# A change to a kernel

A Trainium2 kernel in raw Bass. Each change is traced through the code before it is run; then its result is given, and at the end why.

## The inputs

From the reference program:

~~~python
D_MODEL = 1024
BATCH = 1
SEQ = 256
DEPTH = 2
D_MIX = D_MODEL
HEAD_DIM = 64
A_HEADS = 6
A_DIM = A_HEADS * HEAD_DIM
IDX_HEADS = 4
IDX_DIM = 64
TOPK_MAX = 256
Q_BLOCK = 128
B_HEADS = 6
B_DK = 64
B_DV = 64
B_DIM = B_HEADS * B_DV
HGRN_CHUNK = 64
C_GROUPS = 4
C_DIM = D_MIX - A_DIM - B_DIM
C_GROUP_DIM = C_DIM // C_GROUPS
C_CHUNK = 128
ROPE_THETA = 10000.0
F_DENSE = 2816
N_EXPERTS = 8
TOP_K = 2
F_EXPERT = 3584
N_DENSE = (DEPTH + 1) // 2
N_MOE = DEPTH // 2
EPS = 1e-6
IN_WIDTHS = (A_DIM, HEAD_DIM, HEAD_DIM, IDX_HEADS * IDX_DIM, IDX_DIM, IDX_HEADS, B_HEADS * B_DK, B_HEADS * B_DK, B_HEADS * B_DV, B_HEADS * B_DV, 2 * C_DIM)
IN_DIM = sum(IN_WIDTHS)
NSA_HEADS = 6
NSA_KV_GROUPS = 2
NSA_REP = NSA_HEADS // NSA_KV_GROUPS
N_BRANCH = 3
CMP_LEN = 32
CMP_STRIDE = 16
CMP_HIDDEN = 2 * HEAD_DIM
SEL_BLOCK = 64
SEL_TOP_N = 16
WINDOW = 512
NSA_Q_BLOCK = 32
MLA_HEADS = 5
MLA_Q_RANK = 256
MLA_KV_RANK = 128
MLA_NOPE_DIM = 64
MLA_ROPE_DIM = 32
MLA_V_DIM = 64
def setup_inputs(seed=0):
    out = dict(first_inputs(seed))
    for name, value in second_inputs(seed + 1).items():
        if name != "x":
            out[name + "_2"] = value
    return out
def setup_inputs(seed=0):
    import zlib
    import numpy as np
    out = dict(_drawn_inputs(seed))
    spreads = {}
    factors = {'hgrn_out_norm': 5.238,
     'gmlp_vnorm_g': 7.005,
     'gmlp_vnorm_b': 5.12,
     'gmlp_b_s': 7.888,
     'ln1_gain_2': 2.981,
     'cmp_pos_k_2': 8.0,
     'cmp_pos_v_2': 11.847,
     'mla_q_norm_2': 8.0,
     'mla_kv_norm_2': 8.0,
     'ret_gn_gain_2': 6.437,
     'ln2_gain_2': 4.414}
    for name, (base, spread) in spreads.items():
        noise = np.random.default_rng([zlib.crc32(name.encode()), seed]).standard_normal(out[name].shape)
        drawn = base * np.exp(spread * noise) if base else spread * noise
        out[name] = __import__('jax').numpy.asarray(drawn.astype(out[name].dtype))
    for name, factor in factors.items():
        out[name] = (out[name] * factor).astype(out[name].dtype)
    return out
~~~

## The kernel

This version passes the check below. Parts that the changes do not touch are left out, as marked.

~~~python
from contextlib import ExitStack
import numpy as np
import concourse.bass as bass
from concourse import mybir
F32 = mybir.dt.float32
I32 = mybir.dt.int32
ALU = mybir.AluOpType
ACT = mybir.ActivationFunctionType
AX = mybir.AxisListType.X
P = 128
S = 256
D = 1024
KD = D // P
DEPTH = 2
# ... lines 15 to 19 left out
F_DENSE, F_EXPERT, D_FF, NE = 2816, 3584, 4096, 8
SLOTS, SLOT = 7, 4096
# ... lines 22 to 25 left out
def constants():
    parts = []
# ... lines 28 to 30 left out
    def add(name, a):
        a = np.asarray(a, np.float32)
        a = a.reshape(a.shape[0], -1)
        if a.shape[0] < P:
            a = np.concatenate([a, np.zeros((P - a.shape[0], a.shape[1]), np.float32)])
        CONST[name] = (sum(x.shape[1] for x in parts), a.shape[1])
        parts.append(a)
# ... lines 38 to 54 left out
    def rates(theta, dim, heads, at, width=P):
# ... lines 56 to 87 left out
def vector_rows():
    at = [0, 0, 0]
    for tile, name, rows in ((0, "c", 8), (0, "g_norm_mix", 16), (0, "g_norm_ffn", 16), (0, "g_final", 8),
# ... lines 91 to 94 left out
        VEC_LOADS.append((name, tile, at[tile], rows))
# ... lines 96 to 100 left out
vector_rows()
IN1 = [(0, 512), (512, 836), (836, 1220), (1220, 1604), (1604, 1988), (1988, 2372), (2372, 2884)]
IN2 = [(0, 512), (512, 1024), (1024, 1426), (1426, 1906), (1906, 2226), (2226, 2546), (2546, 2866)]
IN1_ORDER = (4, 3, 2, 1, 6, 0, 5)
# ... lines 105 to 112 stand in the diff
def expert_items(kind, g):
    return [(kind, g, b) for b in range(EXPERT_GROUPS[g][1] // 512)]
def stream_items():
    before = [("ada", 0, i) for i in range(4)]
    experts, after = [], []
    for layer in range(DEPTH):
        out = before
        for i in IN1_ORDER:
            if i == 5:
                out += [("ada", 0, 4), ("ada", 0, 5)] * (layer == 0) + [("gmlp", layer)]
            out.append(("in1", layer, i))
        if layer == 0:
# ... lines 125 to 137 stand in the diff
        experts += expert_items("egate", g) + expert_items("eup", g)
        if g:
            experts += expert_items("edown", g - 1)
    experts += expert_items("edown", n - 1)
    for layer in range(DEPTH):
# ... lines 143 to 145 left out
        for kind in ("sup", "sdown"):
            for i in range(n):
                after += [(kind, layer, i), (kind + "room", layer, i)]
    assert len(experts) % SLOTS == 0
    return before, experts, after
BEFORE, EXPERTS, AFTER = stream_items()
FIRST_EXPERT = len(BEFORE)
FIRST_AFTER = FIRST_EXPERT + NE * len(EXPERTS)
PLACE = {item: n for n, item in enumerate(BEFORE)}
# ... lines 155 to 158 left out
        self.known, self.names, self.last = known, {}, {}
    def up(self, engine, *name):
        self.last[engine] = self.last.get(engine, 0) + 1
        if name:
            assert (engine, *name) not in self.names, name
            self.names[(engine, *name)] = self.last[engine]
        return 1
    def at(self, engine, *name):
        if self.known is None:
            return 1
        return self.known[(engine, *name)]
    def now(self, engine):
        return self.last[engine]
def program(nc, given, out, known, stop=None, dumps=None):
    count = Counts(known)
    up, at, now = count.up, count.at, count.now
    with ExitStack() as ctx:
        def sb(name, shape, dt=F32):
            return ctx.enter_context(nc.sbuf_tensor(name, shape, dt))
        def sem(name):
            return ctx.enter_context(nc.semaphore(name))
# ... lines 180 to 183 left out
        xT = sb("xT", [P, KD, S])
        hT = sb("hT", [P, KD, S])
        mixT = sb("mixT", [P, KD, S])
        cond = sb("cond", [P, KD])
        mods = sb("mods", [P, DEPTH, 48])
# ... lines 189 to 193 left out
        acc = ctx.enter_context(nc.psum_tensor("acc", [P, 4, 512], F32))
        wrk = ctx.enter_context(nc.psum_tensor("wrk", [P, 4, 512], F32))
# ... lines 196 to 212 left out
            return vec[:, t, r + i:r + i + n]
        params_landed = sem("params_landed")
        landed = [sem(f"landed{i}") for i in range(SLOTS)]
        freed_by_pe = sem("freed_by_pe")
# ... lines 217 to 223 stand in the diff
        picked = sem("picked")
        pick_turned = sem("pick_turned")
        pick_ready = sem("pick_ready")
        gathered = sem("gathered")
        tokens_ready = sem("tokens_ready")
        rows_ready = sem("rows_ready")
        scattered = sem("scattered")
        share_added = sem("share_added")
# ... lines 232 to 237 stand in the diff
        first_picked = sem("first_picked")
# ... lines 239 to 245 stand in the diff
            kind = item[0]
# ... lines 247 to 255 stand in the diff
        for n, item in enumerate(BEFORE):
            note(n, item)
        before_experts = dict(counts)
        for i, item in enumerate(EXPERTS):
            note(FIRST_EXPERT + i, item)
        assert counts["pe"] - before_experts["pe"] == FREED
        counts["pe"] += FREED * (NE - 1)
        for i in range(SLOTS):
            s_, v_, d_ = free[FIRST_EXPERT + len(EXPERTS) - SLOTS + i]
            free[FIRST_AFTER - SLOTS + i] = (s_, v_ + d_ * (NE - 1), 0)
        for i, item in enumerate(AFTER):
            note(FIRST_AFTER + i, item)
        def free_of(n):
            return free[n][0], free[n][1]
        def freeing(item):
            assert free[PLACE[item]][0] is freed_by_pe
            return free[PLACE[item]][1]
        def slot_of(item):
            return ring[:, PLACE[item] % SLOTS, :]
        def w_cols(item, width):
            return slot_of(item)[:, 0:KD * width].rearrange("p (k f) -> p k f", k=KD)
        def by_rows(w):
            return w.rearrange("(k p) f -> p k f", p=P)
        g = given
        def loads(item):
# ... lines 281 to 284 left out
            if item[0] == "in2" and item[2] == 0:
                w = by_rows(g["w_in_2"][item[1]])
                v = w_cols(item, 512)
# ... lines 288 to 290 left out
            if kind in ("in1", "in2"):
                a, b = (IN1 if kind == "in1" else IN2)[item[2]]
                w = g["w_in" if kind == "in1" else "w_in_2"][item[1]]
                return [(w_cols(item, b - a), by_rows(w)[:, :, a:b])]
# ... lines 295 to 309 stand in the diff
                return [(v[:, :, h, :], w[:, :, h * (D_FF // 2) + S * item[2]:h * (D_FF // 2) + S * item[2] + S]) for h in range(2)]
            if kind == "sdown":
                v = s.rearrange("p (h t d) -> p h t d", h=2, t=2)
# ... lines 313 to 342 left out
        for n, item in enumerate(BEFORE):
# ... lines 344 to 348 left out
        for i, item in enumerate(AFTER):
# ... lines 350 to 352 left out
        def landing(item):
            n = PLACE[item]
            return landed[n % SLOTS], land[n]
# ... lines 356 to 364 left out
        x_landed, c_landed, rest_landed = sem("x_landed"), sem("c_landed"), sem("rest_landed")
# ... lines 366 to 379 left out
        def body_sync(sp):
# ... lines 381 to 383 left out
            for n, item in enumerate(BEFORE):
# ... lines 385 to 391 left out
                if n >= SLOTS:
                    sp.wait_ge(*free_of(n - SLOTS))
                for place, src in loads(item):
                    sp.dma_start(place, src).then_inc(landed[n % SLOTS], 16)
            if stop is None:
                sources = {"egate": g["moe_w_gate"], "eup": g["moe_w_up"], "edown": g["moe_w_down"]}
                def expert_load(item, n, which):
# ... lines 399 to 401 left out
                    if kind == "edown":
                        f += 512 * b
                        rows = 2 if w == 1024 else 1
                        sp.dma_start(ring[:, n % SLOTS, :].rearrange("p (b x) -> p b x", b=4 // rows),
                                     src[f:f + 512].rearrange("(b p j) d -> p b (j d)", p=P, j=rows)).then_inc(landed[n % SLOTS], 16)
# ... lines 407 to 430 left out
        accv = acc[:, :, :].rearrange("p b (h t) -> p (b h) t", t=S)
# ... lines 432 to 434 left out
        def settle(eng, name, s):
            eng.wait_ge(s, now(name))
# ... lines 437 to 561 left out
        def ada_dve(dve, l, i):
            item = ("ada", l, i)
            w = w_cols(item, 512)
            dve.wait_ge(*landing(item))
            n = 12 * l + i
            if n >= ADA_BY_PE + 2 and n not in LATE_ADA:
                dve.wait_ge(pe_done, at("pe", "ada", n - 2 - len(LATE_ADA) if n - 2 in LATE_ADA else n - 2))
            dst = ada_part(n)
            for k in range(KD):
                if k == 0:
                    ins = dve.tensor_scalar(dst, w[:, k, :], cond[:, k:k + 1], None, ALU.mult)
                else:
                    settle(dve, "dve", dve_done)
                    ins = dve.scalar_tensor_tensor(dst, w[:, k, :], cond[:, k:k + 1], dst, ALU.mult, ALU.add)
                if k < KD - 1:
                    ins.then_inc(dve_done, up("dve"))
                else:
                    ins.then_inc(freed_by_dve, 1)
        def ada_bank(n):
            return wrk[:, 2, 0:48] if n in LATE_ADA else wrk[:, 3, 64 * (n // 12):64 * (n // 12) + 48]
        def ada_pe(pe, l, i):
            n = 12 * l + i
            pe.wait_ge(freed_by_dve, n + 1 - ADA_BY_PE)
            for j in range(4):
                mm = pe.matmul(ada_bank(n)[:, 4 * i + j:4 * i + j + 1], ada_part(n)[:, j * P:(j + 1) * P], ones[:, 0:1],
                               start=True, stop=True)
            mm.then_inc(pe_done, up("pe", "ada", n))
# ... lines 589 to 593 left out
        def ada_end_dve(dve, l, first, last):
            dve.wait_ge(pe_done, at("pe", "ada", 12 * l + last))
            a, b = 4 * first, 4 * last + 4
            dve.tensor_tensor(mods[:, l, a:b], ada_bank(12 * l + last)[:, a:b], columns("b_ada", 48 * l + a, b - a), ALU.add)\
               .then_inc(dve_done, up("dve", "mods", l, last))
            settle(dve, "dve", dve_done)
            if l and first != 4:
                gain_dve(dve, l, 0 if first == 0 else 1)
# ... lines 602 to 624 left out
        def keep_busy_pe(pe, n, bank=acc):
# ... lines 626 to 792 left out
        Z = lambda o, *shape: carve(SCR, o, *shape)
# ... lines 794 to 847 left out
        def att_pe(pe, tag, branches, beside=lambda u: None, late=()):
# ... lines 849 to 860 left out
        def att_dve(dve, tag, branches, beside=lambda u: None):
# ... lines 862 to 909 left out
        def att_act(act, tag, branches, beside=lambda u: None):
# ... lines 911 to 1137 left out
        def kv_pe(pe, l, a):
# ... lines 1139 to 1145 left out
            for t in range(2):
                for turn in range(2):
                    for h in range(2):
                        r = HD * ((h + turn) % 2)
                        mm = pe.matmul(acc[HD * h:HD * h + HD, 2 + r // HD, S * t:S * t + S], r_kT[r:r + HD, 2 * a + t, HD * h:HD * h + HD],
                                       r_pick[4 * a + 2 * h + t][r:r + HD].rearrange("p b v -> p (b v)"), start=True, stop=True,
                                       skip_group_check=True)
# ... lines 1153 to 1257 left out
        def picks_pool(pool, l, a):
            if a == 0:
                pool.wait_ge(dve_done, at("dve", "index", l, 3))
# ... lines 1261 to 1263 left out
            else:
                pool.wait_ge(dve_done, at("dve", "band end", l) if l else at("dve", "mods", 0, 9))
# ... lines 1266 to 1283 left out
        def head_norm_dve(dve, l):
# ... lines 1285 to 1287 left out
            dve.wait_ge(pe_done, at("pe", "o sums", l))
# ... lines 1289 to 1293 left out
            for lo, hi in ((0, 2), (2, 3)):
                n = (hi - lo) * S
                dve.tensor_tensor(mixT[:, 3 + lo:3 + hi, :], r_o[:, lo:hi, :], wrk[:, 1 + lo // 2, 0:n].rearrange("p (a t) -> p a t", t=S), ALU.mult)\
                   .then_inc(dve_done, up("dve", "b out", l) if lo else up("dve"))
        F_ACT = Z(0, 8, S)
        F_SIL = Z(2048, 4, S)
        def tile_base(kind, l):
            return {"dense": 0, "moe": F_DENSE // P, "mlp": F_DENSE // P + NE * UP_TILES + l * (D_FF // P)}[kind]
# ... lines 1302 to 1388 stand in the diff
            return lambda k: mods[:, l, o + k:o + k + 1]
        def gain_col(i):
            return lambda k: gain[:, i, k:k + 1]
        def residual_of(tag):
            return lambda k: (dve_done, at("dve", "residual", tag, k))
        def x_ready(l):
            return residual_of(("ffn", 0)) if l else (lambda k: (act_done, at("act", "x")))
# ... lines 1396 to 1453 left out
        def step1_act(act, l, step):
            n = number1(l, step)
            kind, _, name = step.partition(" ")
            if kind == "p":
                plan, i = plan1_place(l, name)
                if name == "bg0":
                    act.wait_ge(dve_done, at("dve", "index", l, 3))
# ... lines 1461 to 1475 left out
        def block1_pe(pe, l):
# ... lines 1477 to 1502 left out
            def beside(u):
                if u < 3:
                    kv_pe(pe, l, u)
                else:
                    inter_pe(pe, l, u - 3)
            att_pe(pe, tag, branches1(l), beside)
            items = out_items("out1", l)
# ... lines 1510 to 1522 left out
        def block1_act(act, l):
# ... lines 1524 to 1546 left out
            def beside(u):
                if u < 3:
                    kv_act(act, l, u)
# ... lines 1550 to 1590 left out
            def beside(u):
                if 2 <= u < 5:
                    states_dve(dve, l, u - 2)
                elif u == 5:
                    head_sum_dve(dve, l)
# ... lines 1596 to 1646 left out
        MOE = tile_base("moe", 0)
# ... lines 1648 to 1693 left out
                dve.tensor_tensor(m_cmp[2 + t], m_cmp[2 + t], K("before").rearrange("p (a b) -> p a b", a=NE), ALU.mult)\
# ... lines 1695 to 1746 left out
            dve.tensor_tensor(o_same, o_same, K("before").rearrange("p (a b) -> p a b", a=NE), ALU.mult).then_inc(ordered, 1)
# ... lines 1748 to 2368 left out
        STEPS_FIRST = ("p nq0", "p nq1", "p nq2", "p nkc", "p nvc", "p nks", "r nkc", "p nvs0", "p nvs1", "r nks", "p nkw",
                       "r nq0", "p nvw0", "r nq1", "p nvw1", "r nkw", "p ng0", "r nq2", "p ng1", "p cq0", "p cq1")
        BESIDE = (("p ckv", "p kpe"), ("p rq0", "sums"), ("p rq1", "r kpe"), ("p rq2", "r rq0"), ("p rk0", "r rq1"),
# ... lines 2372 to 2432 left out
        def steps_beside(u):
            first = len(STEPS_FIRST) + sum(len(steps) for steps in BESIDE[:u])
            return range(first, first + len(BESIDE[u])) if u < len(BESIDE) else ()
        def branches2(l):
            out = []
            for i, br, g_ in [(i, br, g_) for i in range(3) for br in range(3) for g_ in range(2)]:
# ... lines 2439 to 2447 left out
                out.append(dict(q=q, k=k, v=v, mask=K("cmp_hide") if br == 0 else K("causal"), kind="cmp" if br == 0 else "causal",
                                scale=float(HD) ** -0.5, gate=lambda t, c=3 * h + br: n_gate[:, t, c:c + 1], first=br == 0,
                                last=br == 2, head=2 * i + g_, p0=HD * (h % 2), place=mixT[HD * (h % 2):HD * (h % 2) + HD, h // 2, :],
# ... lines 2451 to 2462 left out
        UPPER = slice(HD, P)
# ... lines 2464 to 2466 left out
        def ret_pe(pe, l):
# ... lines 2468 to 2506 left out
            items = out_items("out2", l)
# ... lines 2508 to 2525 left out
        def ret_dve(dve, l):
            decay = slot_of(("decay", l))[:, 0:5 * 384].rearrange("p (h n) -> p h n", h=5)
            dve.wait_ge(*landing(("decay", l)))
            for h in range(5):
# ... lines 2530 to 2532 left out
                ins = dve.tensor_tensor(t_a[h % 4], wrk[:, h % 4, 0:384], decay[:, h, :], ALU.mult)
                if h < 4:
                    ins.then_inc(dve_done, up("dve", "decayed", l, h))
                else:
                    ins.then_inc(freed_by_dve, 1)
            parts = ((UPPER, slice(0, 1), wrk[UPPER, 2:3, 0:S]),
# ... lines 2539 to 2560 left out
        def late_norm_act(act, tag, x_ready, gain_of):
            for k in range(KD):
                act.wait_ge(*x_ready(k))
                act.activation(late_squares[:, k, :], xT[:, k, :], ACT.Square).then_inc(act_done, up("act", "squares", tag, k))
                act.activation(hT[:, k, :], xT[:, k, :], ACT.Identity, scale=gain_of(k), bias=0.0).then_inc(act_done, up("act", "h", tag, k))
            root_act(act, at("dve", "mean square", tag), ("root", tag), late_rstd)
        def late_norm_pe(pe, tag):
# ... lines 2568 to 2570 left out
            mm.then_inc(pe_done, up("pe", "sum of squares", tag))
        def late_norm_dve(dve, tag):
            dve.wait_ge(pe_done, at("pe", "sum of squares", tag))
            dve.tensor_scalar(late_rstd, wrk[:, 3, 0:S], 1.0 / D, EPS, ALU.mult, ALU.add).then_inc(dve_done, up("dve", "mean square", tag))
            inverse_root_dve(dve, ("root", tag), late_rstd)
            settle(dve, "dve", dve_done)
        N_UP = D_FF // 512
        ALL_ACTS = Z(0, 32, S)
        A4 = ALL_ACTS.rearrange("p (h a) s -> p h a s", h=2)
        z_sums = Z(8448, 2, 4, S)
        z_flat = Z(8448, 2, 1024)
# ... lines 2582 to 2591 stand in the diff
            kind, l, i = mlp_item(l, n)
            return kind + "room", l, i
        def up_blocks(l, i):
            v = slot_of(("sup", l, i)).rearrange("p (k h c) -> p k h c", k=KD, h=2)
            return {(a, b): v[:, 4 * a:4 * a + 4, b, :] for a in range(2) for b in range(2)}
        def down_blocks(l, i):
            v = slot_of(("sdown", l, i)).rearrange("p (h t b m x) -> p h t b m x", h=2, t=2, b=2, m=4)
            return {(a, b): v[:, a, :, b] for a in range(2) for b in range(2)}
        def weight_sum(l, n, i):
            v = slot_of(mlp_room(l, n))[:, (i - 1) * 1024:i * 1024]
# ... lines 2602 to 2612 left out
        def rise_fast_pe(pe, l, i):
            item = ("sup", l, i)
            raw = up_blocks(l, i)
            ts = {n: weight_sum(l, i, n) for n in (1, 2, 3, 4)}
            stationary = {1: raw[0, 0], 2: raw[1, 0], 3: raw[1, 1], 4: ts[4], 5: ts[1], 6: ts[2], 7: ts[3]}
            moving = {1: hT[:, 0:4, 0:P], 2: hT[:, 4:8, 0:P], 3: token_sums[:, 3], 4: hT[:, 4:8, P:S],
                      5: token_sums[:, 0], 6: token_sums[:, 1], 7: token_sums[:, 2]}
            pe.wait_ge(*landing(item))
            for o, x in enumerate(UP_ORDER):
                if i:
                    pe.wait_ge(combined, combined_at(l, i - 1) + LAST_READ[x])
# ... lines 2624 to 2639 left out
            mm.then_inc(freed_by_pe, 2)
        def fall_fast_pe(pe, l, i):
            raw = down_blocks(l, i)
            n = N_UP + i
            ts = {j: weight_sum(l, n, j) for j in (1, 2, 3, 4)}
            sums = act_sums(i)
            stationary = {1: raw[0, 0], 2: raw[1, 0], 3: raw[1, 1], 4: ts[4], 5: ts[1], 6: ts[2], 7: ts[3]}
            low, high = (A4[:, h, 2 * i:2 * i + 2, :] for h in range(2))
            moving = {1: low[:, :, 0:P], 2: high[:, :, 0:P], 3: sums[:, 3], 4: high[:, :, P:S], 5: sums[:, 0], 6: sums[:, 1], 7: sums[:, 2]}
            last = i == N_UP - 1
            pe.wait_ge(*landing(("sdown", l, i)))
            pe.wait_ge(squared, N_UP * l + i + 1)
            for x in LAST_ORDER if last else UP_ORDER:
# ... lines 2653 to 2662 left out
                if i == 0:
                    pe.wait_ge(combined, combined_at(l, N_UP - 1) + LAST_READ[x])
# ... lines 2665 to 2668 left out
                if last and x != LAST_ORDER[-1]:
                    mm.then_inc(fallen, 1)
            mm.then_inc(freed_by_pe, 2)
# ... lines 2672 to 2690 left out
        def weight_sums_dve(dve, l, n):
            room = mlp_room(l, n)
            raw = up_blocks(l, n) if n < N_UP else down_blocks(l, n - N_UP)
            t1, t2, t3, t4 = (weight_sum(l, n, i) for i in (1, 2, 3, 4))
            dve.wait_ge(*landing(mlp_item(l, n)))
            dve.wait_ge(*free_of(PLACE[room] - SLOTS))
            if n < N_UP:
                parts = [(lambda v: v)]
            else:
                parts = [(lambda v: v[:, 0]), (lambda v: v[:, 1])]
            for out_, a, b, wait in ((t1, raw[0, 1], raw[0, 0], 0), (t3, raw[1, 1], raw[0, 1], 0), (t2, raw[1, 1], t1, 1), (t4, raw[1, 0], t2, 3)):
                if wait:
                    dve.wait_ge(weights_summed, weights_at(l, n, wait))
                for part in parts:
                    ins = dve.tensor_tensor(part(out_), part(a), part(b), ALU.subtract)
                ins.then_inc(weights_summed, 1)
        def token_sums_dve(dve, l):
            s1, s2, s3, s4 = (token_sums[:, i] for i in range(4))
# ... lines 2709 to 2716 left out
        def act_sums_dve(dve, l, i):
            s1, s2, s3, s4 = (act_sums(i)[:, j] for j in range(4))
            low, high = (A4[:, h, 2 * i:2 * i + 2, :] for h in range(2))
# ... lines 2720 to 2722 left out
            base = 4 * (N_UP * l + i)
# ... lines 2724 to 2729 left out
        def combine_dve(dve, l, i):
            def two(v):
                return v.rearrange("p (t x) -> p t x", t=2)
            def z_(h, tok):
                return z_sums[:, i % 2].rearrange("p (h t) s -> p h t s", h=2)[:, h, :, tok * P:(tok + 1) * P]
            p2, p5, p6, p7, p3, p4 = (two(up_region(x)) for x in UP_ORDER[1:])
            own = combined_at(l, i)
            first = two(kept[:, i % 2, :])
            v2, v3, v4 = two(u2), two(u3), two(u4)
# ... lines 2739 to 2759 left out
            def four(v):
                return v.rearrange("p (m x) -> p m x", m=4)
# ... lines 2762 to 2765 left out
            def add(out_, a, b):
                dve.tensor_tensor(out_, a, b, ALU.add).then_inc(dve_done, up("dve"))
# ... lines 2768 to 2806 left out
        def block2_pe(pe, l):
# ... lines 2808 to 2819 left out
            def beside(u):
                for n in steps_beside(u):
                    step_pe(pe, l, n)
# ... lines 2823 to 2829 left out
        def block2_act(act, l):
# ... lines 2831 to 2844 left out
            def beside(u):
                for n in steps_beside(u):
                    step_act(act, l, n)
                if u == LATENTS_AT:
                    latent_squares_act(act, l)
                if u == LATENTS_AT + 2:
                    root_act(act, at("dve", "latent mean squares", l), ("latent root", l), l_tmp[:, 0:512])
                if u == SHARED_KEY_AT:
                    shared_key_act(act, l)
# ... lines 2854 to 2857 left out
        def block2_dve(dve, l):
# ... lines 2859 to 2869 left out
            def beside(u):
                if u == LATENTS_AT + 3:
                    latents_dve(dve, l)
                for n in steps_beside(u):
                    step_dve(dve, l, n)
# ... lines 2875 to 2884 left out
        def end_act(act):
            x_ready = residual_of(("mlp", 1))
            for k in range(KD):
                act.wait_ge(*x_ready(k))
                act.activation(end_squares[:, k, :], xT[:, k, :], ACT.Square).then_inc(act_done, up("act"))
# ... lines 2890 to 2898 left out
        def end_pe(pe):
# ... lines 2900 to 2903 left out
            mm.then_inc(pe_done, up("pe", "end sums"))
# ... lines 2905 to 2908 left out
        def end_dve(dve):
            dve.wait_ge(pe_done, at("pe", "end sums"))
# ... lines 2911 to 2920 left out
        def _(sp):
            body_sync(sp)
            for t in range(2):
# ... lines 2924 to 2927 left out
                sp.dma_start(out[0, rows, 512:D], y_tok[:, t, 512:D]).then_inc(out_landed, 16)
            sp.wait_ge(out_landed, 64)
        @block.gpsimd
        def _(pool):
            start_pool(pool)
            for l in range(DEPTH):
                picks_pool(pool, l, 0)
# ... lines 2935 to 2940 stand in the diff
            block1_act(act, 0)
            dense_act(act)
            block1_act(act, 1)
# ... lines 2944 to 2993 left out
~~~

## The check

Each version is built for the chip and then run in the instruction-level simulator with its race detector on. The run must end, and the outputs must be finite and agree with the reference within bounds. A version can fail by a data race, a semaphore race, a deadlock, NaN or inf, wrong values, a read of memory that it has not written, or a refusal by the build. The simulator fills memory that was never written with NaN and refuses most reads of bytes that still belong to an earlier tile.

## Change 1, to the kernel above

~~~diff
--- before.py
+++ after.py
@@ -105,8 +105,12 @@
 ADA_BY_PE = 10
 DENSE_ADA = [(0, 10), (0, 11)] + [(1, i) for i in range(12)]
 LATE_SUMS = range(6, 10)
-def dense_ada(g):
-    return range(3 * g, min(3 * g + 3, len(DENSE_ADA)))
+D_UNITS = (F_DENSE // 256 + 1) // 2
+DENSE_ADA_AT = (0, 1, 3, 4, 6, 7, 9, 10, 11, 12, 13, 14, 15, 16)
+def d_pairs(u):
+    return min(2, F_DENSE // 256 - 2 * u)
+def dense_step(n):
+    return (("sgate", "srise")[n % 2], n // 2) if n < 2 * D_UNITS else ("sfall", n - 2 * D_UNITS)
 def ffn_groups(width):
     return [(f, min(512, width - f)) for f in range(0, width, 512)]
 EXPERT_GROUPS = [(f, min(1024, F_EXPERT - f)) for f in range(0, F_EXPERT, 1024)]
@@ -125,13 +129,10 @@
             out += [("ada", 0, 6), ("ada", 0, 7), ("ada", 0, 8), ("ada", 0, 9)]
         out += [("out1", layer, h) for h in range(2)]
         if layer == 0:
-            groups = ffn_groups(F_DENSE)
-            for g in range(len(groups)):
-                out += [("gate", g), ("up", g)]
-                out += [("ada", *DENSE_ADA[n]) for n in dense_ada(g)]
-                if g:
-                    out.append(("down", g - 1))
-            out.append(("down", len(groups) - 1))
+            for n in range(3 * D_UNITS):
+                kind, u = dense_step(n)
+                out += [(kind, u), (kind + "room", u)]
+                out += [("ada", *DENSE_ADA[i]) for i, step in enumerate(DENSE_ADA_AT) if step == n - 1]
     before.append(("router",))
     n = len(EXPERT_GROUPS)
     for g in range(n):
@@ -217,7 +218,6 @@
         freed_by_dve = sem("freed_by_dve")
         pe_done, act_done = sem("pe_done"), sem("act_done")
         dve_done, pool_done = sem("dve_done"), sem("pool_done")
-        ffn_up = sem("ffn_up")
         ffn_silu = sem("ffn_silu")
         ffn_act = sem("ffn_act")
         ffn_read = sem("ffn_read")
@@ -232,6 +232,9 @@
         ordered = sem("ordered")
         light_turned, light_ready = sem("light_turned"), sem("light_ready")
         general_up = sem("general_up")
+        d_first_sums, d_weight_sums, d_token_sums = sem("d_first_sums"), sem("d_weight_sums"), sem("d_token_sums")
+        d_act_sums_done, d_produced, d_first_kept = sem("d_act_sums_done"), sem("d_produced"), sem("d_first_kept")
+        d_combined, d_fallen = sem("d_combined"), sem("d_fallen")
         weights_summed, tokens_summed, acts_summed = sem("weights_summed"), sem("tokens_summed"), sem("acts_summed")
         produced, first_kept, combined = sem("produced"), sem("first_kept"), sem("combined")
         z_ready, squared, fallen = sem("z_ready"), sem("squared"), sem("fallen")
@@ -239,7 +242,7 @@
         quarters_picked = sem("quarters_picked")
         last_rows, last_weights, last_share = sem("last_rows"), sem("last_weights"), sem("last_share")
         out_landed = sem("out_landed")
-        free, counts = {}, {"pe": 0, "dve": 0, "up": 0}
+        free, counts = {}, {"pe": 0, "dve": 0}
         UP_TILES = F_EXPERT // P
         FREED = len(EXPERTS)
         def note(n, item):
@@ -247,9 +250,6 @@
             if kind == "decay" or (kind == "ada" and item[1:] >= (0, ADA_BY_PE)):
                 counts["dve"] += 1
                 free[n] = (freed_by_dve, counts["dve"], 0)
-            elif kind == "up":
-                counts["up"] += ffn_groups(F_DENSE)[item[-1]][1] // P
-                free[n] = (ffn_up, counts["up"], 0)
             else:
                 counts["pe"] += 1
                 free[n] = (freed_by_pe, counts["pe"], FREED)
@@ -295,15 +295,19 @@
             if kind in ("out1", "out2"):
                 w = g["w_out" if kind == "out1" else "w_out_2"][item[1]]
                 return [(w_cols(item, 512), by_rows(w)[:, :, item[2] * 512:item[2] * 512 + 512])]
-            if kind in ("gate", "up"):
-                f, n = ffn_groups(F_DENSE)[item[1]]
-                return [(w_cols(item, n), by_rows(g["ffn_w_" + kind][0])[:, :, f:f + n])]
-            if kind == "down":
-                f, n = ffn_groups(F_DENSE)[item[1]]
-                return [(s[:, 0:n * KD].rearrange("p (j d) -> p j d", d=D),
-                         g["ffn_w_down"][0, f:f + n].rearrange("(j p) d -> p j d", p=P))]
-            if kind in ("suproom", "sdownroom"):
+            if kind.endswith("room"):
                 return []
+            if kind in ("sgate", "srise"):
+                n, first = P * d_pairs(item[1]), S * item[1]
+                v = s[:, 0:2 * KD * n].rearrange("p (k h c) -> p k h c", k=KD, h=2)
+                w = by_rows(g["ffn_w_gate" if kind == "sgate" else "ffn_w_up"][0])
+                return [(v[:, :, h, :], w[:, :, h * (F_DENSE // 2) + first:h * (F_DENSE // 2) + first + n]) for h in range(2)]
+            if kind == "sfall":
+                t, first = d_pairs(item[1]), S * item[1]
+                v = s[:, 0:2 * t * D].rearrange("p (h t d) -> p h t d", h=2, t=t)
+                w = g["ffn_w_down"][0]
+                return [(v[:, h], w[h * (F_DENSE // 2) + first:h * (F_DENSE // 2) + first + P * t].rearrange("(t p) d -> p t d", p=P))
+                        for h in range(2)]
             if kind == "sup":
                 v = s.rearrange("p (k h c) -> p k h c", k=KD, h=2)
                 w = by_rows(g["w_up_2"][item[1]])
@@ -1302,87 +1306,258 @@
         def group_base(kind, l):
             n_d, n_e, n_m = (len(ffn_groups(w)) for w in (F_DENSE, F_EXPERT, D_FF))
             return {"dense": 0, "moe": n_d, "mlp": n_d + NE * n_e + l * n_m}[kind]
-        def dense_items(g):
-            return ("gate", g), ("up", g), ("down", g)
-        def ffn_up_pe(pe, g, width, items, base, gbase, beside=lambda j: None):
-            f, n = ffn_groups(width)[g]
-            gate, up_ = items
-            for j in range(n // P):
-                i = base + 4 * g + j
-                if i >= 3:
-                    pe.wait_ge(ffn_act, i - 2)
-                for item, lo in ((gate, 0), (up_, S)):
-                    if item is None:
-                        continue
-                    if j == 0:
-                        pe.wait_ge(*landing(item))
-                    w = w_cols(item, n)
-                    for k in range(KD):
-                        if i == 0 and lo == 0:
-                            pe.wait_ge(act_done, at("act", "h", ("ffn", 0), k))
-                        mm = pe.matmul(wrk[:, i % 3, lo:lo + S], w[:, k, j * P:(j + 1) * P], hT[:, k, :],
-                                       start=(k == 0), stop=(k == KD - 1))
-                    if item is gate and j == n // P - 1:
-                        mm.then_inc(freed_by_pe, 1)
-                mm.then_inc(ffn_up, 1)
-                beside(j)
-        def ffn_down_pe(pe, g, width, item, base, gbase, tag):
-            groups = ffn_groups(width)
-            f, n = groups[g]
-            w = slot_of(item)[:, 0:n * KD].rearrange("p (j d) -> p j d", d=D)
-            pe.wait_ge(*landing(item))
-            pe.wait_ge(ffn_act, base + 4 * g + n // P)
-            for m in range(KD):
-                for j in range(n // P):
-                    mm = pe.matmul(accv[:, m, :], w[:, j, m * P:(m + 1) * P], F_ACT[:, 4 * (g % 2) + j, :],
-                                   start=(g == 0 and j == 0 and m % 2 == 0), stop=(g == len(groups) - 1 and j == n // P - 1),
-                                   skip_group_check=True)
-                if g == len(groups) - 1 and m in (1, 3, 5):
-                    mm.then_inc(pe_done, up("pe", "down", tag, m))
-            mm.then_inc(freed_by_pe, 1)
-        def down_wait(tag, item, m):
-            return (freed_by_pe, freeing(item)) if m >= 6 else (pe_done, at("pe", "down", tag, m | 1))
+        D_RISES, D_FALLS = 2 * D_UNITS, D_UNITS
+        DENSE_ACTS = Z(6144, 2, F_DENSE // (2 * P), S)
+        d_zs = [Z(0, 1024), Z(1024, 1024)]
+        d_silu = Z(2048, 1024)
+        d_kept = [Z(3072, S), Z(11776, S)]
+        d_u2, d_u3, d_u4 = (Z(3328 + S * i, S) for i in range(3))
+        d_w2, d_w3, d_w4, d_first = (Z(2048 + 512 * i, 512) for i in range(4))
+        PRODUCT = {1: wrk[:, 0, :], 2: wrk[:, 1, :], 5: wrk[:, 2, :], 6: acc[:, 0, :], 7: acc[:, 1, :], 3: acc[:, 2, :], 4: acc[:, 3, :]}
+        UP_ORDER, LAST_ORDER = (1, 2, 5, 6, 7, 3, 4), (1, 6, 5, 7, 2, 4, 3)
+        LAST_READ = {1: 1, 2: 1, 5: 5, 6: 2, 7: 4, 3: 6, 4: 7}
+        token_sums = mixT[:, :, :].rearrange("p k t -> p (k t)").rearrange("p (s k t) -> p s k t", s=4, k=4)
+        def d_item(n):
+            return dense_step(n)
+        def d_room(n):
+            kind, u = d_item(n)
+            return kind + "room", u
+        def d_unit(n):
+            return n // 2 if n < D_RISES else n - D_RISES
+        def d_blocks(n):
+            u = d_unit(n)
+            t = d_pairs(u)
+            if n < D_RISES:
+                v = slot_of(d_item(n))[:, 0:KD * 2 * t * P].rearrange("p (k h c) -> p k h c", k=KD, h=2)
+                return {(a, b): v[:, 4 * a:4 * a + 4, b, :] for a in range(2) for b in range(2)}
+            v = slot_of(d_item(n))[:, 0:2 * t * D].rearrange("p (h t b m x) -> p h t b m x", h=2, t=t, b=2, m=4)
+            return {(a, b): v[:, a, :, b] for a in range(2) for b in range(2)}
+        def d_weight_sum(n, i):
+            t = d_pairs(d_unit(n))
+            v = slot_of(d_room(n))[:, (i - 1) * 512 * t:i * 512 * t]
+            return v.rearrange("p (k c) -> p k c", k=4) if n < D_RISES else v.rearrange("p (t m x) -> p t m x", t=t, m=4)
+        def d_act_sums(f):
+            t = d_pairs(f)
+            return d_zs[f % 2][:, 0:512 * t].rearrange("p (s t x) -> p s t x", s=4, t=t)
+        def d_z(n):
+            t = d_pairs(d_unit(n))
+            return d_zs[n % 2][:, 0:512 * t].rearrange("p (h t s) -> p h t s", h=2, t=t)
+        def d_acts(u):
+            return DENSE_ACTS[:, :, 2 * u:2 * u + d_pairs(u), :]
+        def d_stationary(n):
+            raw = d_blocks(n)
+            t = {i: d_weight_sum(n, i) for i in (1, 2, 3, 4)}
+            return {1: raw[0, 0], 2: raw[1, 0], 3: raw[1, 1], 4: t[4], 5: t[1], 6: t[2], 7: t[3]}
+        def d_weights_pe(pe, n, x):
+            if x == 5:
+                pe.wait_ge(d_first_sums, 2 * n + 1)
+            if x == 6:
+                pe.wait_ge(d_weight_sums, 2 * n + 1)
+            if x == 7:
+                pe.wait_ge(d_first_sums, 2 * n + 2)
+            if x == 4:
+                pe.wait_ge(d_weight_sums, 2 * n + 2)
+        def dense_rise_pe(pe, n):
+            stationary = d_stationary(n)
+            moving = {1: hT[:, 0:4, 0:P], 2: hT[:, 4:8, 0:P], 3: token_sums[:, 3], 4: hT[:, 4:8, P:S],
+                      5: token_sums[:, 0], 6: token_sums[:, 1], 7: token_sums[:, 2]}
+            pe.wait_ge(*landing(d_item(n)))
+            for x in UP_ORDER:
+                if n:
+                    pe.wait_ge(d_combined, 7 * (n - 1) + LAST_READ[x])
+                d_weights_pe(pe, n, x)
+                if n == 0 and x in (3, 5, 6):
+                    pe.wait_ge(d_token_sums, {5: 1, 6: 3, 3: 4}[x])
+                for t in range(d_pairs(d_unit(n))):
+                    for k in range(4):
+                        if n == 0 and t == 0 and x in (1, 2):
+                            pe.wait_ge(act_done, at("act", "h", ("ffn", 0), k if x == 1 else 4 + k))
+                        mm = pe.matmul(PRODUCT[x][:, t * P:(t + 1) * P], stationary[x][:, k, t * P:(t + 1) * P], moving[x][:, k, :],
+                                       start=(k == 0), stop=(k == 3), skip_group_check=True)
+                if x != UP_ORDER[-1]:
+                    mm.then_inc(d_produced, 1)
+            mm.then_inc(freed_by_pe, 2)
+        def dense_fall_pe(pe, f):
+            n = D_RISES + f
+            stationary, sums = d_stationary(n), d_act_sums(f)
+            low, high = (d_acts(f)[:, h] for h in range(2))
+            moving = {1: low[:, :, 0:P], 2: high[:, :, 0:P], 3: sums[:, 3], 4: high[:, :, P:S], 5: sums[:, 0], 6: sums[:, 1], 7: sums[:, 2]}
+            last = f == D_FALLS - 1
+            pe.wait_ge(*landing(d_item(n)))
+            pe.wait_ge(ffn_act, d_tiles(f))
+            for x in LAST_ORDER if last else UP_ORDER:
+                d_weights_pe(pe, n, x)
+                if x in (3, 5, 6):
+                    pe.wait_ge(d_act_sums_done, 4 * f + {5: 1, 6: 3, 3: 4}[x])
+                if f == 0:
+                    pe.wait_ge(d_combined, 7 * (D_RISES - 1) + LAST_READ[x])
+                for t in range(d_pairs(f)):
+                    for m in range(4):
+                        mm = pe.matmul(PRODUCT[x][:, m * P:(m + 1) * P], stationary[x][:, t, m, :], moving[x][:, t, :],
+                                       start=(f == 0 and t == 0 and m == 0), stop=(last and t == d_pairs(f) - 1), skip_group_check=True)
+                if last and x != LAST_ORDER[-1]:
+                    mm.then_inc(d_fallen, 1)
+            mm.then_inc(freed_by_pe, 2)
+        def d_tiles(u):
+            return 2 * sum(d_pairs(i) for i in range(u + 1))
+        def d_adas(n):
+            return [i for i, step in enumerate(DENSE_ADA_AT) if step == n]
         def dense_pe(pe):
-            n = len(ffn_groups(F_DENSE))
-            for g in range(n + 1):
-                def sums(j):
-                    due = []
-                    if j == 0 and g and len(dense_ada(g - 1)) == 3:
-                        due = [dense_ada(g - 1)[2]]
-                    if j >= 2 and len(dense_ada(g)) > j - 2:
-                        due = [dense_ada(g)[j - 2]]
-                    for n in due:
-                        if n not in LATE_SUMS:
-                            ada_pe(pe, *DENSE_ADA[n])
-                if g < n:
-                    ffn_up_pe(pe, g, F_DENSE, dense_items(g)[:2], 0, 0, sums)
-                if g >= 1:
-                    ffn_down_pe(pe, g - 1, F_DENSE, dense_items(g - 1)[2], 0, 0, ("ffn", 0))
+            for n in range(D_RISES + D_FALLS):
+                for i in d_adas(n - 2):
+                    if i not in LATE_SUMS:
+                        ada_pe(pe, *DENSE_ADA[i])
+                if n == D_RISES + D_FALLS - 1:
+                    for i in d_adas(n - 1):
+                        ada_pe(pe, *DENSE_ADA[i])
+                if n < D_RISES:
+                    dense_rise_pe(pe, n)
+                else:
+                    dense_fall_pe(pe, n - D_RISES)
         def dense_act(act):
-            for i in range(F_DENSE // P):
-                act.wait_ge(ffn_up, i + 1)
-                if i >= 4:
-                    act.wait_ge(ffn_act, i - 3)
-                act.activation(F_SIL[:, i % 4, :], wrk[:, i % 3, 0:S], ACT.Silu).then_inc(ffn_silu, 1)
+            for n in range(D_RISES):
+                w = P * d_pairs(d_unit(n))
+                act.wait_ge(d_produced, 6 * n + 1)
+                act.activation(d_kept[n % 2][:, 0:w], PRODUCT[1][:, 0:w], ACT.Copy).then_inc(d_first_kept, 1)
+                if n % 2:
+                    u = n // 2
+                    act.wait_ge(d_combined, 7 * n)
+                    if u:
+                        act.wait_ge(ffn_act, d_tiles(u - 1))
+                    act.activation(d_silu[:, 0:4 * w], d_zs[0][:, 0:4 * w], ACT.Silu).then_inc(ffn_silu, 2 * d_pairs(u))
+            act.wait_ge(d_fallen, LAST_ORDER.index(1) + 1)
+            act.activation(d_first, PRODUCT[1], ACT.Copy).then_inc(d_first_kept, 1)
+        def dense_pool(pool):
+            for n in range(D_RISES + D_FALLS):
+                raw = d_blocks(n)
+                pool.wait_ge(*landing(d_item(n)))
+                pool.wait_ge(*free_of(PLACE[d_room(n)] - SLOTS))
+                for out_, a, b in ((d_weight_sum(n, 1), raw[0, 1], raw[0, 0]), (d_weight_sum(n, 3), raw[1, 1], raw[0, 1])):
+                    if n < D_RISES:
+                        pool.tensor_tensor(out_, a, b, ALU.subtract).then_inc(d_first_sums, 1)
+                    else:
+                        for t in range(d_pairs(d_unit(n))):
+                            ins = pool.tensor_tensor(out_[:, t], a[:, t], b[:, t], ALU.subtract)
+                        ins.then_inc(d_first_sums, 1)
+        def d_weight_sums_dve(dve, n):
+            raw = d_blocks(n)
+            t1, t2, t4 = (d_weight_sum(n, i) for i in (1, 2, 4))
+            parts = [slice(None)] if n < D_RISES else list(range(d_pairs(d_unit(n))))
+            for out_, a, b, wait in ((t2, raw[1, 1], t1, (d_first_sums, 2 * n + 1)), (t4, raw[1, 0], t2, (d_weight_sums, 2 * n + 1))):
+                dve.wait_ge(*wait)
+                for t in parts:
+                    ins = dve.tensor_tensor(out_[:, t], a[:, t], b[:, t], ALU.subtract)
+                ins.then_inc(d_weight_sums, 1)
+        def d_token_sums_dve(dve):
+            s1, s2, s3, s4 = (token_sums[:, i] for i in range(4))
+            for k in (3, 7):
+                dve.wait_ge(act_done, at("act", "h", ("ffn", 0), k))
+            dve.tensor_tensor(s1, hT[:, 0:4, P:S], hT[:, 4:8, P:S], ALU.add).then_inc(d_token_sums, 1)
+            dve.tensor_tensor(s3, hT[:, 0:4, 0:P], hT[:, 0:4, P:S], ALU.subtract).then_inc(d_token_sums, 1)
+            dve.wait_ge(d_token_sums, 1)
+            dve.tensor_tensor(s2, s1, hT[:, 0:4, 0:P], ALU.subtract).then_inc(d_token_sums, 1)
+            dve.wait_ge(d_token_sums, 3)
+            dve.tensor_tensor(s4, hT[:, 4:8, 0:P], s2, ALU.subtract).then_inc(d_token_sums, 1)
+        def d_act_sums_dve(dve, f):
+            s1, s2, s3, s4 = (d_act_sums(f)[:, j] for j in range(4))
+            low, high = (d_acts(f)[:, h] for h in range(2))
+            dve.wait_ge(ffn_act, d_tiles(D_UNITS - 1) if f == 1 else d_tiles(f))
+            if f >= 2:
+                dve.wait_ge(freed_by_pe, freeing(d_room(D_RISES + f - 2)))
+            dve.tensor_tensor(s1, low[:, :, P:S], high[:, :, P:S], ALU.add).then_inc(d_act_sums_done, 1)
+            dve.tensor_tensor(s3, low[:, :, 0:P], low[:, :, P:S], ALU.subtract).then_inc(d_act_sums_done, 1)
+            dve.wait_ge(d_act_sums_done, 4 * f + 1)
+            dve.tensor_tensor(s2, s1, low[:, :, 0:P], ALU.subtract).then_inc(d_act_sums_done, 1)
+            dve.wait_ge(d_act_sums_done, 4 * f + 3)
+            dve.tensor_tensor(s4, high[:, :, 0:P], s2, ALU.subtract).then_inc(d_act_sums_done, 1)
+        def d_combine_dve(dve, n):
+            t = d_pairs(d_unit(n))
+            def split(v):
+                return v[:, 0:t * P].rearrange("p (t x) -> p t x", t=t)
+            def z_(h, tok):
+                return d_z(n)[:, h, :, tok * P:(tok + 1) * P]
+            p2, p5, p6, p7, p3, p4 = (split(PRODUCT[x]) for x in UP_ORDER[1:])
+            first, v2, v3, v4 = split(d_kept[n % 2]), split(d_u2), split(d_u3), split(d_u4)
+            dve.wait_ge(d_first_kept, n + 1)
+            if n >= 2 and n % 2 == 0:
+                dve.wait_ge(ffn_silu, d_tiles(d_unit(n) - 1))
+            dve.wait_ge(d_produced, 6 * n + 2)
+            dve.tensor_tensor(z_(0, 0), p2, first, ALU.add).then_inc(d_combined, 1)
+            if n + 1 < D_RISES + D_FALLS:
+                d_weight_sums_dve(dve, n + 1)
+            dve.wait_ge(d_produced, 6 * n + 4)
+            dve.tensor_tensor(v2, p6, first, ALU.add).then_inc(d_combined, 1)
+            dve.wait_ge(d_combined, 7 * n + 2)
+            dve.tensor_tensor(v4, p5, v2, ALU.add).then_inc(d_combined, 1)
+            dve.wait_ge(d_produced, 6 * n + 5)
+            dve.tensor_tensor(v3, p7, v2, ALU.add).then_inc(d_combined, 1)
+            dve.wait_ge(d_combined, 7 * n + 4)
+            dve.tensor_tensor(z_(1, 1), p5, v3, ALU.add).then_inc(d_combined, 1)
+            dve.wait_ge(d_produced, 6 * n + 6)
+            dve.tensor_tensor(z_(1, 0), p3, v4, ALU.add).then_inc(d_combined, 1)
+            dve.wait_ge(freed_by_pe, freeing(d_room(n)))
+            dve.tensor_tensor(z_(0, 1), p4, v3, ALU.add).then_inc(d_combined, 1)
+            if n % 2:
+                u = n // 2
+                dve.wait_ge(d_combined, 7 * (n + 1))
+                dve.wait_ge(ffn_silu, d_tiles(u))
+                silu = d_silu[:, 0:512 * t].rearrange("p (h t s) -> p h t s", h=2, t=t)
+                for h in range(2):
+                    ins = dve.tensor_tensor(d_acts(u)[:, h], silu[:, h], d_z(n)[:, h], ALU.mult)
+                ins.then_inc(ffn_act, 2 * t)
+        def dense_end_dve(dve):
+            def four(v):
+                return v.rearrange("p (m x) -> p m x", m=4)
+            x11, x21, x12, x22 = (xT[:, 4 * b:4 * b + 4, tok * P:(tok + 1) * P] for b in range(2) for tok in range(2))
+            p = {x: four(PRODUCT[x]) for x in UP_ORDER}
+            first, v2, v3, v4 = (four(v) for v in (d_first, d_w2, d_w3, d_w4))
+            def add(out_, a, b):
+                dve.tensor_tensor(out_, a, b, ALU.add).then_inc(dve_done, up("dve"))
+            def onto(x, v, m, name=None):
+                for j in range(4):
+                    dve.scalar_tensor_tensor(x[:, j, :], v[:, j, :], mods[:, 0, 40 + m + j:41 + m + j], x[:, j, :], ALU.mult, ALU.add)\
+                       .then_inc(dve_done, up("dve", "residual", ("ffn", 0), m + j) if name else up("dve"))
+            def fallen(x):
+                dve.wait_ge(d_fallen, LAST_ORDER.index(x) + 1)
+            dve.wait_ge(d_first_kept, D_RISES + 1)
+            fallen(6)
+            add(v2, p[6], first)
+            settle(dve, "dve", dve_done)
+            fallen(5)
+            add(v4, p[5], v2)
+            settle(dve, "dve", dve_done)
+            onto(x12, v4, 4)
+            fallen(7)
+            add(v3, p[7], v2)
+            settle(dve, "dve", dve_done)
+            onto(x21, v3, 0)
+            add(v4, p[5], v3)
+            fallen(2)
+            add(v2, p[2], first)
+            settle(dve, "dve", dve_done)
+            onto(x22, v4, 4)
+            onto(x11, v2, 0)
+            fallen(4)
+            onto(x21, p[4], 0, True)
+            dve.wait_ge(freed_by_pe, freeing(d_room(D_RISES + D_FALLS - 1)))
+            onto(x12, p[3], 4, True)
         def dense_dve(dve):
-            groups = ffn_groups(F_DENSE)
-            for g, (f, n) in enumerate(groups):
-                if g >= 2:
-                    dve.wait_ge(freed_by_pe, freeing(("down", g - 2)))
-                for j in range(n // P):
-                    i = 4 * g + j
-                    dve.wait_ge(ffn_silu, i + 1)
-                    dve.tensor_tensor(F_ACT[:, 4 * (g % 2) + j, :], F_SIL[:, i % 4, :], wrk[:, i % 3, S:2 * S], ALU.mult)\
-                       .then_inc(ffn_act, 1)
-                    if j < len(dense_ada(g)):
-                        ada_dve(dve, *DENSE_ADA[dense_ada(g)[j]])
+            d_token_sums_dve(dve)
+            d_weight_sums_dve(dve, 0)
+            for n in range(D_RISES + D_FALLS):
+                if n < D_RISES:
+                    d_combine_dve(dve, n)
+                    if n == D_RISES - 1:
+                        d_act_sums_dve(dve, 0)
+                elif n + 1 < D_RISES + D_FALLS:
+                    d_weight_sums_dve(dve, n + 1)
+                    d_act_sums_dve(dve, n + 1 - D_RISES)
+                for i in d_adas(n):
+                    ada_dve(dve, *DENSE_ADA[i])
+            ada_end_dve(dve, 1, 8, 11)
             ada_end_dve(dve, 1, 0, 3)
-            ada_end_dve(dve, 1, 8, 11)
             ada_end_dve(dve, 0, 10, 11)
-            for m in range(KD):
-                dve.wait_ge(*down_wait(("ffn", 0), ("down", len(groups) - 1), m))
-                dve.scalar_tensor_tensor(xT[:, m, :], accv[:, m, :], mods[:, 0, 40 + m:41 + m], xT[:, m, :], ALU.mult, ALU.add)\
-                   .then_inc(dve_done, up("dve", "residual", ("ffn", 0), m))
+            dense_end_dve(dve)
         def out_items(kind, l):
             return [(kind, l, 0), (kind, l, 1)]
         def mod_col(l, o):
@@ -2582,10 +2757,6 @@
         kept = Z(10496, 2, S)
         u2, u3, u4 = (Z(11008 + S * i, S) for i in range(3))
         w2, w3, w4 = (Z(11008 + 512 * i, 512) for i in range(3))
-        UP_ORDER, LAST_ORDER = (1, 2, 5, 6, 7, 3, 4), (1, 6, 5, 7, 2, 4, 3)
-        LAST_READ = {1: 1, 2: 1, 5: 5, 6: 2, 7: 4, 3: 6, 4: 7}
-        PRODUCT = {1: wrk[:, 0, :], 2: wrk[:, 1, :], 5: wrk[:, 2, :], 6: acc[:, 0, :], 7: acc[:, 1, :], 3: acc[:, 2, :], 4: acc[:, 3, :]}
-        token_sums = mixT[:, :, :].rearrange("p k t -> p (k t)").rearrange("p (s k t) -> p s k t", s=4, k=4)
         def mlp_item(l, n):
             return ("sup", l, n) if n < N_UP else ("sdown", l, n - N_UP)
         def mlp_room(l, n):
@@ -2935,6 +3106,8 @@
                 wide_decays_pool(pool, l)
                 picks_pool(pool, l, 1)
                 picks_pool(pool, l, 2)
+                if l == 0:
+                    dense_pool(pool)
         @block.scalar
         def _(act):
             start_act(act)
~~~

### Trace

1. Hunks in order.
- H1: `dense_ada` gives way to `D_UNITS` = (11+1)//2 = 6, `DENSE_ADA_AT`, `d_pairs` (2,2,2,2,2,1) and `dense_step`.
- H2: the stream holds 18 steps, each an item plus a room; ada i is streamed after step `DENSE_ADA_AT[i]`+1.
- H3/H4: `ffn_up` removed; eight `d_*` semaphores added.
- H5/H6: the "up" freeing count is removed; every dense item and room counts on `freed_by_pe`.
- H7: loads for `sgate`, `srise`, `sfall`; rooms load nothing.
- H8: new dense code on PE, ACT, Pool and DVE; scratch regions; PSUM `wrk` 0-2 and `acc` 0-3; `token_sums` in `mixT`.
- H9: shared constants moved up. H10: `dense_pool` called for l == 0.

2. Scratch columns: `d_zs` 0-2048, `d_silu` 2048-3072, `d_kept[0]` 3072-3328, `d_u2..4` 3328-4096, `DENSE_ACTS` 6144-11776 (2×11×256), `d_kept[1]` 11776-12032. `w2..w4` of the passing code reach 12544, so the size holds. `d_w2..d_first` cover 2048-4096 and are written only after `d_fallen`. Where `ada_part` and the norm scratch lie is left out.

3. Can the ring deadlock? With P the place of step 0 and I/R for item/room: I0 P, R0 +1, I1 +2, R1 +3, A0 +4, I2 +5, R2 +6, A1 +7, I3 +8, R3 +9, I4 +10, R4 +11, A2 +12, I5 +13, R5 +14, A3 +15, I6 +16.
- I3 needs R0 freed, R3 needs I1.
- I4 needs R1 and R4 needs A0, which DVE frees after combine 0; Pool's room write for n=4 waits for it through `free_of(PLACE[d_room(n)] - SLOTS)`.
- A2 needs I2, and is used after combine 3.

In the dense tail: I10 +27, R10, A6 +29, I11 +30, R11, A7 +32, I12 +33, R12, A8 +35, I13 +36. I12 needs A5 (+26, step 7 in `DENSE_ADA_AT`, index 5 → after combine 7). A8 needs R10, I13 needs A6, freed after combine 9. Every dependency points backwards, so no cycle comes from slots. `freed_by_pe` rises by 2 per step, matching item plus room in `note`.

4. Ada order. PE runs `ada_pe` for `d_adas(n - 2)` before step n and waits `freed_by_dve >= n+1-ADA_BY_PE`. `ada_dve` for ada number m waits for PE's ada m-2, apart from the first two and the `LATE_ADA` cases. Index 2 (step 3) needs index 0, done before PE step 2. Index 10 (number 22, step 13) has m-2 = 20; `LATE_ADA` is left out, but with `LATE_SUMS` 6..9 (numbers 18-21) the fallback is 20-2-4 = 14, already done. Index 12 (number 24 would exceed 23): corrected next.

5. `DENSE_ADA` index i is number 10+i, so index 13 is 23 and `LATE_SUMS` is numbers 16-19, that is (1,4)..(1,7). Number 20 (step 13) falls back to 18-4 = 14. Number 22 (step 15) needs 20, run before PE step 15, which needs only DVE's step 13. Number 23 (step 16) needs 21, before PE step 16. At n=17 PE runs indices 12 and 13. `d_weight_sums_dve(17)` precedes `ada_dve` in DVE's n=16 trip. The chain closes. Non-late sums use `wrk[:, 3]`, no product bank. The three `ada_end_dve` reads: the first waits for number 23, PE's last write to that bank, so no read overlaps a write there.

6. PSUM reuse across rises. `d_combined` per step: 1 reads p2, 2 p6, 3 p5, 4 p7, 5 p5, 6 p3, 7 p4, matching `LAST_READ`. Product 1 is read by ACT only; count 1 follows `d_first_kept >= n+1`. `d_produced` gives 6 per rise: p2 at +2, p5 and p6 at +4, p7 +5, p3 +6, p4 through `freed_by_pe`. `start=(k == 0)` for t=1 clears the bank's bits after t=0's group has ended; the Trainium skill, "PSUM — Partial Sum Buffer", says data stays. Falls start once per bank at f=0, t=0, m=0, and nothing else writes those seven banks meanwhile.

7. `d_kept[n % 2]`: ACT writes at n after `d_produced >= 6n+1`; that matmul waited `d_combined >= 7(n-1)+1`, which covers step n-2's reads. `d_u2` at step n: written after `d_produced >= 6n+4`; product 5 waited 7(n-1)+5, covering the reads at counts 3 and 4. `d_u4`, last read at count 6, is rewritten after `d_combined >= 7n+2`. `d_u3` likewise after that wait. Closed.

8. `d_zs`. Even n≥2 writes `d_zs[0]` after `ffn_silu >= d_tiles(u-1)`. ACT reads after `d_combined >= 7n` (all of step n-1). `d_silu` is rewritten after `ffn_act >= d_tiles(u-1)`. Is `d_zs[1]` at odd n=3 safe against step 1's multiply? DVE's `ffn_silu` wait at n=2 does not cover it. But combine 3 waits `d_first_kept >= 4`, issued on ACT before its `ffn_act` wait. No semaphore chain passes through `ffn_act` for the first write `z_(0, 0)`. It is a same-engine write after read with all of step 2's instructions between. The Trainium skill, "PSUM — Partial Sum Buffer", states that the VectorE queue is strict FIFO, and step 2's `d_combined` waits cover instructions issued after the multiply, so in-order completion covers it.

9. `d_act_sums_dve`. f=0 writes `d_zs[0]` after `ffn_act >= d_tiles(0)` = 4, long met. The last reader is ACT's silu at n=11; DVE waited `ffn_silu >= 22` inside combine 11. It reads `d_acts(0)`, covered. f=1 writes `d_zs[1]` after `ffn_act >= 22`, covering the last multiply. f≥2 waits for fall f-2. The self-waits 4f+1 and 4f+3 cover s1 and s2. PE waits 1, 3, 4 for products 5, 6, 3; product 7's s3 lies under 3.

10. Weight sums. Pool reads SBUF only, after landing and room freeing; its two ops write disjoint parts and neither reads the other. DVE's t2 waits `d_first_sums >= 2n+1`, inheriting Pool's waits; t4 waits for t2. The item slot is freed by PE's last matmul, which waited `d_weight_sums >= 2n+2` and earlier `d_first_sums >= 2n+2`. For falls only the last of two Pool ops increments; each core runs its partitions in order. `picks_pool` at l=1 comes after, and at l=0 waits only on block 1 events. Fall operands per t are 3-D.

11. `token_sums` overwrites `mixT` after `act h (ffn,0)`, which follows the residual and so out1's matmuls. Last unit: first = 1280, n = 128, ends at 1408 and 2816, in bounds. `ffn_silu` and `ffn_act` total 22 = `F_DENSE // P`, as `tile_base` expects. `group_base` is unchanged.

12. End. `d_first` (3584-4096) overlaps `d_u3`/`d_u4`; ACT waits `d_fallen >= 1`, and fall 0 waited 7·11+7. ACT reads product 1 alone in its bank. `add(v4, p[5], v3)` overwrites `d_w4` after a settle covering `onto(x12)`. `add(v2, p[2], first)` follows the settle after v3. `onto(x21, p[4])` follows the settle covering its first update. Sums: x11 = p1+p2; x12 = U4+p3; x21 = U3+p4; x22 = U3+p5. In rises z(h=0,tok1) = p4+v3 and z(1,0) = p3+v4, the same mapping; with s4 = A12-s2 and t4 = B21-t2, p4 = A22·t4 enters with a plus, and U3+p4 expands to A21B11+A22B21. `mods[:, 0, 40:48]` is settled in `ada_end_dve`. A residual k is named before x22 or x11 could lag: those come earlier on the same counter.

13. No certain fault is found. The riskiest new access is the rewrite of `d_zs[1]` after the multiply (step 8), closed by the later `dve.wait_ge(d_combined, 7 * n + 4)` of the even step on the in-order queue; next is the unseen place of `ada_part` against the new scratch. The forecast is a pass.

Verdict before the run: it passes the check (chance of passing: 66 in 100).

### Result

The version passed the check. It also gave the right result on a Trainium2 chip.

## Why change 1 passed

A near version failed with a data race:

~~~text
PsumBankConflict: PSUM bank conflict (core 0): DVE READ(wrk) and the earlier PE WRITE(wrk) both use PSUM bank 7, partitions 0-31, and nothing orders them: the earlier instruction is PE instruction #1619 and engine DVE is only synchronized with PE instructions through #1559.
Prior Instruction I-4759 :  PE Matmult out=[dt.float32@wrk_set+1643:[[2048, 128], [1, 1]]] in=[dt.float32@const_set+128:[[1709, 128], [1, 1]], dt.float32@scratch_set+12560:[[13200, 128], [1, 128]]] start_tensor_calc=True stop_tensor_calc=True tile_size=(128, 128) tile_position=(0, 0)  update:S[pe_done]++1
[cut]
~~~

From that version to this one:

~~~diff
--- before.py
+++ after.py
@@ -1555,6 +1555,6 @@
                 for i in d_adas(n):
                     ada_dve(dve, *DENSE_ADA[i])
+            ada_end_dve(dve, 1, 8, 11)
             ada_end_dve(dve, 1, 0, 3)
-            ada_end_dve(dve, 1, 8, 11)
             ada_end_dve(dve, 0, 10, 11)
             dense_end_dve(dve)
~~~

The tightest place is PSUM bank 7, `wrk[:, 3]`. `ada_pe` writes its sums there and `ada_end_dve` reads them, in other columns. The Trainium skill, "PSUM — Partial Sum Buffer", says two engines collide in one bank and quadrant even at different addresses, so the guard must cover the bank; the message applies that rule.

The change moves `ada_pe` for numbers 22 and 23 to just before the last fall. DVE's last `ada_dve`, number 23, waits only for PE's number 21. In the near version `ada_end_dve(dve, 1, 0, 3)` comes first and waits for number 15, so its read is unordered against 22 and 23.

The message fits. `wrk_set+1643` is 3×512+64+43, so `4 * i + j` = 43: the last matmul of number 22. The gap from #1559 to #1619 is 60, the 56 matmuls of step 16 plus those four. The DVE instruction is cut; it is likely that first read.

With `ada_end_dve(dve, 1, 8, 11)` first, `dve.wait_ge(pe_done, at("pe", "ada", 12 * l + last))` waits for number 23 and covers all three reads.

The original kernel has the near version's order. There both sums ran in group 4, and DVE's `ffn_silu` waits in group 5 followed later PE matmuls through `ffn_up`. The near version on a chip: not run.

The trace in hindsight. Step 5 decided it: the first `ada_end_dve` waits for number 23. Step 13 ranked `d_zs[1]` above this bank.

Step 3 is false in the tail. "I10 +27" is +26; A6, I11, A7, I12, A8 and I13 are +28, +29, +31, +32, +34, +35. "A5 (+26" is +23. "I12 needs A5" is false: I12 needs R9, and R11 needs A5. Every dependency still points backwards.

Step 4's "numbers 18-21" is 16-19, its "Index 10 (number 22" is number 20, and index 12 is number 22, not 24; step 5 corrects the numbering.

Steps 2, 4, 5, 10 and 11 rested on left-out lines (`ada_part`, `LATE_ADA`, `picks_pool`, the norm). The pass settles the doubt on `ada_part` against the new scratch for this run.

To carry over. When a change moves matmuls later in PE's stream and removes the semaphores that followed them, list every other engine's read of that PSUM bank, whatever the columns. Check that in each engine the first such read after those matmuls waits for the last of them.
